# A change to a kernel

A Trainium2 kernel in Tile. Each change is traced through the code before it is run; then its result is given, and at the end why.

## The inputs

From the reference program:

~~~python
D_MODEL = 1024
BATCH = 1
SEQ = 256
DEPTH = 2
N_MIXERS = 2
N_ATTN_LAYERS = (DEPTH + 1) // 2
N_SSM_LAYERS = DEPTH // 2
D_FF = 2816
ATTN_HEADS = 16
ATTN_HEAD_DIM = 64
KV_RANK = 256
IDX_HEADS = 8
IDX_HEAD_DIM = 64
TOPK_MAX = 256
Q_BLOCK = 128
ATTN_Q_DIM = ATTN_HEADS * ATTN_HEAD_DIM
ATTN_IN = ATTN_Q_DIM + KV_RANK + IDX_HEADS * IDX_HEAD_DIM + IDX_HEAD_DIM + IDX_HEADS
SSM_INNER = 2 * D_MODEL
SSM_HEAD_DIM = 64
SSM_HEADS = SSM_INNER // SSM_HEAD_DIM
SSM_GROUPS = 4
SSM_STATE = 128
SSM_CONV = 4
SSM_CHUNK = 128
SSM_CONV_DIM = SSM_INNER + 2 * SSM_GROUPS * SSM_STATE
SSM_IN = SSM_INNER + SSM_CONV_DIM + SSM_HEADS
DEEPNORM_ALPHA = (2.0 * DEPTH) ** 0.25
DEEPNORM_BETA = (8.0 * DEPTH) ** -0.25
LN_EPS = 1e-5
RMS_EPS = 1e-6
kernel_name = 'hybrid_dsa_ssd_macaron_deepnorm'
~~~

The reference program's inputs, by name, type and shape:

~~~text
x: float32 [1, 256, 1024]
ln_g: float32 [2, 3, 1024]
ln_b: float32 [2, 3, 1024]
ffn1_w_in: float32 [2, 1024, 5632]
ffn1_w_out: float32 [2, 2816, 1024]
ffn2_w_in: float32 [2, 1024, 5632]
ffn2_w_out: float32 [2, 2816, 1024]
attn_w_in: float32 [1, 1024, 1864]
attn_kv_norm: float32 [1, 256]
attn_w_uk: float32 [1, 16, 64, 256]
attn_w_uv: float32 [1, 16, 256, 64]
attn_w_out: float32 [1, 1024, 1024]
ssm_w_in: float32 [1, 1024, 5152]
ssm_conv_w: float32 [1, 4, 3072]
ssm_conv_b: float32 [1, 3072]
ssm_dt_bias: float32 [1, 32]
ssm_a_log: float32 [1, 32]
ssm_d: float32 [1, 32]
ssm_norm_g: float32 [1, 2048]
ssm_w_out: float32 [1, 2048, 1024]
~~~

## The kernel

This version passes the check below. Parts that the changes do not touch are left out, as marked.

~~~python
from contextlib import ExitStack
import numpy as np
import concourse.bass as bass
import concourse.tile as tile
from concourse import mybir
from concourse._compat import with_exitstack
from concourse.masks import make_identity
F32 = mybir.dt.float32
F32R = mybir.dt.float32r
AF = mybir.ActivationFunctionType
ALU = mybir.AluOpType
AX = mybir.AxisListType
D = 1024
SEQ = 256
DEPTH = 2
DK = D // 128
FF = 2816
NJ = FF // 128
HEADS = 16
HD = 64
KVR = 256
IH = 8
TOPK = 64
INNER = 2048
SH = 32
SG = 4
ALPHA = (2.0 * DEPTH) ** 0.25
LN_EPS = 1e-5
RMS_EPS = 1e-6
MASKED = -1e30
TAKEN = -3e38
OQ, OC, OQI, OKI, OWI = 0, 1024, 1280, 1792, 1856
OZ, OXS, OB, OCC, ODT = 0, 2048, 4096, 4608, 5120
NA_ATTN = KVR + IH + HD
class Plan:
    def __init__(self):
        self.raws, self.forms = [], []
    def raw(self, a):
        self.raws.append(a)
        return len(self.raws) - 1
    def form(self, r):
        self.forms.append((r, None, False))
        return r
    def append(self, a):
        return self.form(self.raw(a))
    def sum(self, r, other, dma=False):
        self.forms.append((r, other, dma))
WIDE = 2
LAG = 6
FIRST = (8, 12, 16)
SEVEN = (4, 8, 12, 16)
MOST = 2500
def ffn_steps(seven):
    steps, j, o = [], 2 * WIDE, 0
    while j < NJ:
        kind, n = ('S', 4) if j in seven else ('R', 1)
        j += n
        outs = list(range(o, min(o + 4, max(o, j - LAG))))
        o += len(outs)
        steps.append((kind, j - n, outs))
    assert o == NJ - LAG, o
    return steps
def ffn_units(ws, wi, wo, wide, lag, seven, last=True):
    def colblk(c0):
        return wi[:, c0:c0 + 128]
    def ktile(blk):
        n = blk.shape[1]
        return blk.reshape(DK, 128, n).transpose(1, 0, 2)
    def out_unit(j):
        ws.append(wo[j * 128:(j + 1) * 128])
    for w in range(wide):
        j = 2 * w
        blk = np.concatenate([wi[:, j * 128:(j + 2) * 128], wi[:, FF + j * 128:FF + (j + 2) * 128]], axis=1)
        t = ktile(blk)
        for k in range(0, DK, 2):
            ws.append(t[:, k:k + 2].reshape(128, -1))
    def quarter(j, kh):
        blk = np.concatenate([wi[:, j * 128:(j + 2) * 128], wi[:, FF + j * 128:FF + (j + 2) * 128]], axis=1)
        t = ktile(blk)
        return [t[:, k:k + 2].reshape(128, -1) for k in (4 * kh, 4 * kh + 2)]
    for kind, j, outs in ffn_steps(seven):
        if kind == 'S':
            few = len(outs) < 4
            outs = [None] * (4 - len(outs)) + outs
            def out():
                o = outs.pop(0)
                if o is not None:
                    out_unit(o)
            b11 = [ws.append(a) for a in quarter(j, 0)]
            b12 = [ws.raw(a) for a in quarter(j + 2, 0)]
            for i in range(2):
                ws.sum(b11[i], b12[i])
            out()
            b22 = [ws.raw(a) for a in quarter(j + 2, 1)]
            if not few:
                for r in b22:
                    ws.form(r)
            for i in range(2):
                ws.sum(b11[i], b22[i])
            if few:
                for r in b22:
                    ws.form(r)
            out()
            for i in range(2):
                ws.sum(b12[i], b22[i], True)
            b21 = [ws.append(a) for a in quarter(j, 1)]
            out()
            for i in range(2):
                ws.sum(b11[i], b21[i], j < seven[-1] or last)
            out()
        else:
            ws.append(ktile(colblk(j * 128)).reshape(128, -1))
            ws.append(ktile(colblk(FF + j * 128)).reshape(128, -1))
            for o in outs:
                out_unit(o)
    for j in range(NJ - lag, NJ):
        out_unit(j)
def a_units(ws, blk, per):
    t = blk.reshape(DK, 128, -1).transpose(1, 0, 2)
    for k in range(0, DK, per):
        n = min(per, DK - k)
        ws.append(t[:, k:k + n].reshape(128, -1))
def b_units(ws, wi, c0, n):
    for c in range(c0, c0 + n * 128, 128):
        ws.append(wi[:, c:c + 128].reshape(DK, 128, 128).transpose(1, 0, 2).reshape(128, -1))
def attn_units(ws, wi, uk, uv, wo):
    blk = np.concatenate([wi[:, OC:OC + KVR], wi[:, OWI:OWI + IH], wi[:, OKI:OKI + HD]], axis=1)
    a_units(ws, blk, 3)
    a_units(ws, wi[:, OQI:OQI + 512], 2)
    b_units(ws, wi, OQ, 4)
    ukt = uk.transpose(2, 0, 1).reshape(KVR, HEADS * HD)
# ... lines 132 to 139 left out
    def zcol(g):
        return wi[:, OZ + g * 512:OZ + (g + 1) * 512]
    def out(g, k0, k1):
        for k in range(4 * g + k0, 4 * g + k1):
            ws.append(wo[k * 128:(k + 1) * 128])
    def xs(g, i0, i1):
        b_units(ws, wi, OXS + g * 512 + i0 * 128, i1 - i0)
# ... lines 147 to 160 left out
WARM = 3
FILL = 2
def all_units(v):
    ws = Plan()
    ffn_units(ws, v['ffn1_w_in'][0], v['ffn1_w_out'][0], WIDE, LAG, FIRST)
    attn_units(ws, v['attn_w_in'][0], v['attn_w_uk'][0], v['attn_w_uv'][0], v['attn_w_out'][0])
    ffn_units(ws, v['ffn2_w_in'][0], v['ffn2_w_out'][0], WIDE, LAG, SEVEN, False)
    ffn_units(ws, v['ffn1_w_in'][1], v['ffn1_w_out'][1], WIDE, LAG, SEVEN, False)
    ssd_units(ws, v['ssm_w_in'][0], v['ssm_w_out'][0])
    ffn_units(ws, v['ffn2_w_in'][1], v['ffn2_w_out'][1], WIDE, LAG, SEVEN, False)
    return ws
class Weights:
    def __init__(self, nc, raw_tile, split_pool, src, widths, forms, slots, raws):
        self.nc, self.raw_tile, self.sp, self.src = nc, raw_tile, split_pool, src
        self.widths, self.forms, self.slots, self.raws = widths, forms, slots, raws
# ... lines 176 to 194 left out
    def parts(self, u):
        w = self.widths[self.forms[u][0]]
        return [(0, w // 2), (w // 2, w // 2)] if u == 0 else [(0, w)]
    def load(self):
        r = self.loaded
        w = self.widths[r]
        t = self.raw_tile("raw")
        for c, n in self.parts(0) if r == 0 else [(0, w)]:
            self.nc.sync.dma_start(t[:, c:c + n], bass.AP(tensor=self.src.tensor, offset=self.offs[r] + c,
                                                          ap=[[w, 128], [1, n]]))
        self.raw[r] = t
        self.loaded += 1
    def used(self, r):
        self.uses[r] -= 1
        if not self.uses[r]:
            self.raw.pop(r)
            self.dead += 1
    def owe(self, cols):
        self.debt += cols
    def product(self):
        self.debt = max(self.debt - 2400, 0)
    def add(self, u):
        r, other, _ = self.forms[u]
        self.nc.gpsimd.dma_start(self.raw[r], self.raw[other], accum_op=ALU.add)
        self.used(other)
        self.added.add(u)
        self.adds.remove(u)
    def early(self):
        for u in self.adds[:8]:
            r, other, _ = self.forms[u]
            form, use = self.prior[u]
            if max(r, other) < self.loaded and max(form, -1) < self.made and form not in self.late \
                    and (use is None or use < self.summed):
                self.add(u)
    def sum(self):
        u = self.summed
        r, other, dma = self.forms[u]
        while self.loaded <= max(r, other or 0):
            self.load()
        if other is not None and u not in self.added:
            held = [i for i, v in enumerate(self.late) if self.forms[v][0] == r]
            if held:
# ... lines 237 to 244 left out
    def sums(self, ahead=2):
        self.early()
        while self.summed < min(self.n, self.made + ahead):
            u = self.summed
            form = self.prior[u][0]
            if self.forms[u][1] is not None and u not in self.added and (form >= self.made or form in self.late):
                return
            self.sum()
        self.early()
    def make(self, between=None):
# ... lines 255 to 260 left out
        h = self.sp.tile([128, 1024], F32R, name=f"wh{u}", tag="wh", bufs=self.slots)
        lo = self.sp.tile([128, 1024], F32R, name=f"wl{u}", tag="wl", bufs=self.slots)
# ... lines 263 to 282 left out
    def lows(self, keep=0):
        while len(self.late) > max(keep, 0):
            u = self.late.pop(0)
            h, lo = self.hl[u]
            r = self.forms[u][0]
            raw = self.raw[r]
            for c, n in self.parts(u):
                s = slice(c, c + n)
                if u in self.scale:
                    self.nc.vector.scalar_tensor_tensor(lo[:, s], raw[:, s], self.scale[u], h[:, s].bitcast(F32),
# ... lines 293 to 297 left out
    def prefetch(self):
        while self.loaded < self.nraw and self.loaded < self.dead + self.raws:
            self.load()
    def highs(self, n=1):
        while n and self.made < self.n and self.made < self.done + self.slots:
            self.make()
            n -= 1
    def pump(self, n=1, now=False, most=None, sums=True):
        now = now or not self.defer
        if not now:
            self.lows()
        while n and self.made < self.n and self.made < self.done + self.slots:
            if most is not None and self.debt > most and self.made > self.done + 5:
                break
            self.make()
# ... lines 313 to 317 left out
    def get(self, u):
        while self.made <= u:
            assert self.made < self.done + self.slots, (u, self.done)
            self.make()
        if u in self.late:
            self.lows(len(self.late) - 1 - self.late.index(u))
        return self.hl[u]
    def retire(self, upto):
        for u in [u for u in self.hl if u < upto]:
            self.free(u)
    def free(self, u):
        self.hl.pop(u)
        self.done += 1
def head_banks(n, per, base=0):
    return [[base + b + p + 2 * i for i in range(per)] for b in range(0, n, 2 * per) for p in range(2)]
def bcast_rows(ap, off, n):
    return bass.AP(tensor=ap.tensor, offset=ap.offset + off, ap=[[0, 128], [1, n]])
@with_exitstack
def trunk_kernel(ctx: ExitStack, tc: tile.TileContext, widths, forms, x, ln_g, ln_b, wts, kvg, convp,
                 dt_bias, a_log, d_skip, norm_g, out):
    nc = tc.nc
    SLOTS, RAWS = 10, 4
    consts = ctx.enter_context(tc.tile_pool(name="consts", bufs=1))
    ring = ctx.enter_context(tc.tile_pool(name="ring", bufs=1))
    wk = ctx.enter_context(tc.tile_pool(name="wk", bufs=1))
    dram = ctx.enter_context(tc.tile_pool(name="dram", bufs=1, space=bass.MemoryType.DRAM))
    psum = ctx.enter_context(tc.tile_pool(name="psum", bufs=1, space=bass.MemoryType.PSUM))
    ctx.enter_context(tc.manual_schedule())
    cnt = [0]
    def nm(s):
        cnt[0] += 1
        return f"{s}_{cnt[0]}"
    def f4(s):
        return wk.tile([128, 1024], F32, name=nm(s), tag="f4", bufs=12)
    def f2(s):
        return wk.tile([128, 512], F32, name=nm(s), tag="f2", bufs=9)
    def f1(s):
        return wk.tile([128, 256], F32, name=nm(s), tag="f1", bufs=6)
    def r2(s):
        return wk.tile([128, 512], F32R, name=nm(s), tag="r2", bufs=10)
    def tiny(s, n=32):
        return wk.tile([128, n], F32, name=nm(s), tag=f"tiny{n}", bufs=14 if n == 32 else 4)
    def consts_w(s):
        return wk.tile([128, 64], F32, name=nm(s), tag="sp" + s, bufs=1)
    def pmm():
        return psum.tile([128, 512], F32, name=nm("pmm"), tag="pmm", bufs=2)
    spare = [0]
    def pspare(n):
        spare[0] = (spare[0] + 1) % (n + 2)
        if spare[0] < 2:
            return pmm()
        a, b = divmod(spare[0] - 2, 2)
        return psum.tile([128, 512], F32, name=nm("psp"), tag=f"acc{a}{b}", bufs=1)
    def ptr():
        return psum.tile([128, 512], F32, name=nm("ptr"), tag="ptr", bufs=2)
    W = Weights(nc, f4, ring, wts, widths, forms, SLOTS, RAWS)
    xs_ = [consts.tile([128, D], F32, name=f"x{t}") for t in range(2)]
    def load_x(eng, t, hf):
        c = slice(hf * 512, (hf + 1) * 512)
        eng.dma_start(xs_[t][:, c], x[0, t * 128:(t + 1) * 128, c])
    for t in range(2):
        load_x(nc.scalar, t, 0)
    for _ in range(2):
# ... lines 381 to 383 left out
    for _ in range(2):
        W.load()
    half = consts.tile([128, 1], F32, name="half")
    nc.vector.memset(half, 0.5)
    nc.scalar.activation(half, half, AF.Silu)
    ident = consts.tile([128, 128], F32, name="ident")
    make_identity(nc, ident)
    warm = ptr()
    def warm_up(n):
        for i in range(n):
            nc.tensor.transpose(warm[:, (i % 4) * 128:(i % 4 + 1) * 128], ident, ident)
    warm_up(10)
    tri = consts.tile([128, 128], F32, name="tri")
# ... lines 397 to 399 left out
    after = consts.tile([128, 128], F32, name="after")
    nc.gpsimd.memset(after, 1.0)
    nc.gpsimd.affine_select(after, after, pattern=[[-1, 128]], compare_op=ALU.is_gt, fill=0.0,
                            base=0, channel_multiplier=1)
    cbias = consts.tile([128, 128], F32, name="cbias")
# ... lines 405 to 407 left out
    mhalf = consts.tile([128, 1], F32, name="mhalf")
    nc.gpsimd.memset(mhalf, -0.5)
    kvg_sb = consts.tile([128, 2], F32, name="kvg_sb")
    nc.gpsimd.dma_start(kvg_sb, kvg)
    convp_sb = consts.tile([128, 5, 24], F32, name="convp_sb")
    nc.gpsimd.dma_start(convp_sb, convp)
    dtb = consts.tile([128, SH], F32, name="dtb")
    nc.gpsimd.dma_start(dtb, bcast_rows(dt_bias, 0, SH))
    al = consts.tile([128, SH], F32, name="al")
    nc.gpsimd.dma_start(al, bcast_rows(a_log, 0, SH))
    ng_sb = consts.tile([128, 16], F32, name="ng_sb")
    nc.gpsimd.dma_start(ng_sb, norm_g)
    dsk = consts.tile([128, SH], F32, name="dsk")
    nc.gpsimd.dma_start(dsk, bcast_rows(d_skip, 0, SH))
    def rsqrt_pool(src):
        n = src.shape[1]
        o = tiny("rs")
        nc.gpsimd.tensor_tensor(o[:, :n], src, mhalf.to_broadcast([128, n]) if n > 1 else mhalf, op=ALU.pow)
        return o[:, :n]
    def split_psum(H, L, ps):
        nc.scalar.copy(H, ps)
        nc.vector.tensor_sub(L, ps, H.bitcast(F32))
    def mm3(ps, lh, ll, rh, rl, first, last, on=False):
        nc.tensor.matmul(ps, lh, rh, start=first, stop=False, skip_group_check=on)
        nc.tensor.matmul(ps, lh, rl, start=False, stop=False, skip_group_check=on)
        nc.tensor.matmul(ps, ll, rh, start=False, stop=last, skip_group_check=on)
    class XT:
        def __init__(self, ff=False):
            self.ff, self.ps, self.forms = ff, {}, {}
            self.HL = wk.tile([128, DK, 2 * SEQ], F32R, name=nm("xT"), tag="xT", bufs=1)
            self.H, self.L = self.HL[:, :, :SEQ], self.HL[:, :, SEQ:]
        def fill(self, t, hfs=(0, 1)):
            for hf in hfs:
                if self.ff:
                    ps = self.ps[t, hf] = psum.tile([128, 512], F32, name=nm("pxT"), tag=f"acc{t}{hf}", bufs=1)
                else:
                    ps = ptr()
                for i in range(4):
                    k = 4 * hf + i
                    nc.tensor.transpose(ps[:, i * 128:(i + 1) * 128], xs_[t][:, k * 128:(k + 1) * 128], ident)
                sl = (slice(None), slice(4 * hf, 4 * hf + 4), slice(t * 128, (t + 1) * 128))
                split_psum(self.H[sl], self.L[sl], ps.rearrange("p (k t) -> p k t", k=4))
        def sums(self, i):
# ... lines 451 to 453 left out
            def high(name, o):
                self.forms[name] = [wk.tile([128, 512], F32R, name=nm("xf"), tag="f2", bufs=9) for _ in range(2)]
                nc.scalar.copy(self.forms[name][0], o)
            def low(name, o):
                nc.vector.tensor_sub(self.forms[name][1], o, self.forms[name][0].bitcast(F32))
# ... lines 459 to 479 left out
        def side(self, name):
            if name in self.forms:
                H, L = self.forms[name]
                return lambda k: (H[:, k * 128:(k + 1) * 128], L[:, k * 128:(k + 1) * 128])
            t, c = int(name[1]) - 1, int(name[2]) - 1
            sl = slice(t * 128, (t + 1) * 128)
            return lambda k: (self.H[:, 4 * c + k, sl], self.L[:, 4 * c + k, sl])
    def load_ln(i):
        g, b = f4("lng"), f4("lnb")
        nc.gpsimd.dma_start(g, bcast_rows(ln_g, i * D, D))
        nc.gpsimd.dma_start(b, bcast_rows(ln_b, i * D, D))
        return g, b
    def layernorm(t, acc, c, gb, store=False, rest=None, mid=None, pre=None):
# ... lines 493 to 495 left out
        def add(c0, c1, a):
            nc.vector.scalar_tensor_tensor(x_[:, c0:c1], a, c / ALPHA, x_[:, c0:c1], op0=ALU.mult, op1=ALU.add)
        w = D // 2 if rest is None else D // 4
        n = D // w
        for i in range(n):
            if i * w % 512 == 0:
                add(i * w, i * w + 512, acc[i * w // 512])
            if rest is not None and i == n - 1:
                add(i * w, D, rest)
            if pre and i == n - 1:
                pre()
            nc.vector.bn_stats(st[:, i * 6:i * 6 + 6], x_[:, i * w:(i + 1) * w])
# ... lines 508 to 511 left out
        if mid:
            mid()
        hs = [slice(0, 512), slice(512, D)]
        def center(sl):
            nc.vector.scalar_tensor_tensor(x_[:, sl], x_[:, sl], mv[:, 0:1], g[:, sl],
                                           op0=ALU.subtract, op1=ALU.mult)
        def scale(sl):
            nc.vector.scalar_tensor_tensor(x_[:, sl], x_[:, sl], rstd, b[:, sl], op0=ALU.mult, op1=ALU.add)
            if store:
                nc.sync.dma_start(out[0, t * 128:(t + 1) * 128, sl], x_[:, sl])
        if store:
            for sl in hs:
                center(sl)
            for sl in hs if rest is None else [hs[0], slice(512, 768), slice(768, D)]:
                scale(sl)
        else:
            for sl in hs:
                center(sl)
                scale(sl)
    def accs(only=None):
        return {t: [psum.tile([128, 512], F32, name=nm("acc"), tag=f"acc{t}{h}", bufs=1) for h in range(2)]
                for t in range(2) if only in (None, t)}
    def proj_a(ps, xT, t, u0, n, per, retire, k0=0, k1=DK):
        for k in range(k0, k1):
            H, L = W.get(u0 + k // per)
            c = (k % per) * n
            sl = slice(t * 128, (t + 1) * 128)
            mm3(ps, xT.H[:, k, sl], xT.L[:, k, sl], H[:, c:c + n], L[:, c:c + n], k == 0, k == DK - 1)
            if retire and (k % per == per - 1 or k == DK - 1):
                W.retire(u0 + k // per + 1)
    def proj_b(ps, xT, u, retire=True):
        H, L = W.get(u)
        for k in range(DK):
            c = slice(k * 128, (k + 1) * 128)
            mm3(ps, H[:, c], L[:, c], xT.H[:, k, :], xT.L[:, k, :], k == 0, k == DK - 1)
        if retire:
            W.retire(u + 1)
    def proj_w(ps, xT, u):
        H, L = W.get(u)
        for k in range(DK):
            nc.tensor.matmul(ps, H[:, k * 128:(k + 1) * 128], xT.HL[:, k, :], start=k == 0, stop=False)
        for k in range(DK):
            nc.tensor.matmul(ps[:, :SEQ], L[:, k * 128:(k + 1) * 128], xT.H[:, k, :], start=False, stop=k == DK - 1)
        W.retire(u + 1)
    def out_k(acc, t, lh, ll, u, first, last):
        H, L = W.get(u)
        for hf in range(2):
            c = slice(hf * 512, (hf + 1) * 512)
            mm3(acc[t][hf], lh, ll, H[:, c], L[:, c], first, last)
    def tail(acc, c, gb, ks, u, lhs, first, last, hook=None, early=0, ff=False):
        n = len(ks)
        nxt = None
        m = 0 if last else n - 3
        order = [[(i, hf) for hf in range(2) for i in range(n)],
                 [(i, hf) for i in range(m) for hf in range(2)] + [(i, hf) for hf in range(2) for i in range(m, n)]]
        W.highs(8)
        W.lows()
        for t in range(2):
            for s, (i, hf) in enumerate(order[t]):
                if s == n and not t and hook:
                    hook()
                if s == n + FILL and t and not last:
                    nxt = XT(ff)
                    nxt.fill(0)
                H, L = W.get(u + i)
                if t and hf and last:
                    continue
                cs = slice(hf * 512, (hf + 1) * 512)
                mm3(acc[t][hf], *lhs(ks[i], t), H[:, cs], L[:, cs], first and i == 0, i == n - 1)
                if t and hf:
                    W.free(u + i)
                    if s < 2 * n - 2:
                        W.highs()
                        if s < n + FILL - early:
                            W.lows()
            rest = None
            if t and last:
                rest = pmm()[:, :256]
                for q, ps in enumerate((acc[t][1][:, :256], rest)):
                    ws = slice(512 + q * 256, 768 + q * 256)
                    for i, k in enumerate(ks):
                        H, L = W.get(u + i)
                        mm3(ps, *lhs(k, t), H[:, ws], L[:, ws], q == 1 and i == 0, i == n - 1)
            if t:
                W.lows(len(W.late) - 2)
            layernorm(t, acc[t], c, gb, last, rest, (lambda: W.lows(len(W.late) - 1)) if t and not last else None)
            if not t:
                W.highs(8)
                W.lows()
        return nxt
    def ffn(xT, u0, ln_i, first=False, last=False, ff=False, seven_at=SEVEN):
        W.raws = 7
        W.defer = False
        W.debt = 0
        u = u0
        hH, hL = {}, {}
        for w in range(WIDE):
            hH[w], hL[w] = r2("hH"), r2("hL")
        queue = []
        def later(f, d=1):
            while len(queue) < d:
                queue.append([])
            queue[d - 1].append(f)
        def items():
            for f in queue.pop(0) if queue else []:
                f()
        after = []
        def step(n=2, sums=True):
            items()
            W.pump(n, most=MOST, sums=sums)
            while after:
                after.pop(0)()
        ready = {}
        def tr(w):
            pt = psum.tile([128, 512], F32, name=nm("pht"), tag=f"acc1{w}", bufs=1) if w < WIDE else ptr()
            for t in range(2):
                h = ready.pop((t, w))
                for i in range(2):
                    nc.tensor.transpose(pt[:, i * 256 + t * 128:i * 256 + (t + 1) * 128], h[:, i * 128:(i + 1) * 128],
                                        ident)
            nc.scalar.copy(hH[w], pt)
            return lambda: nc.vector.tensor_sub(hL[w], pt, hH[w].bitcast(F32))
        def glu(t, w, c, sil=None):
            g, h = (c[:, :256], c[:, 256:]) if sil is None else (sil, f1("h"))
            nc.scalar.activation(g, c[:, :256], AF.Silu)
            def mul():
                nc.vector.tensor_mul(h, c[:, 256:], g)
                W.owe(800)
                ready[t, w] = h
                if (1 - t, w) in ready:
                    if w >= WIDE and w % 2 == 0:
                        later(lambda: later(lambda f=tr(w): after.append(f)), 2)
                    else:
                        later(lambda: later(tr(w)), 5 - 2 * w if w < WIDE and not first else 2)
            later(mul)
        def wide(t, w, ps, k0, k1):
            proj_a(ps, xT, t, u + 4 * w, 512, 2, t == 1, k0, k1)
        if first:
            W.make(between=lambda: xT.fill(0, [0]))
            warm_up(WARM)
            xT.fill(1, [0])
            for w in range(WIDE):
                ps = [ptr(), ptr()] if w else [pmm(), pmm()]
                for k in range(0, DK, 2):
                    for t in range(2):
                        if (w, k, t) == (0, 0, 1):
                            W.pump(1, now=True)
                        if (w, k) == (0, 2):
                            xT.fill(t, [1])
                            W.pump(1 + 2 * t, now=True)
                        if (w, k, t) == (0, 4, 1):
                            W.pump(3, now=True)
                        wide(t, w, ps[t], k, k + 2)
                    if w:
                        items()
                        W.pump(1, now=True)
                for t in range(2):
                    glu(t, w, ps[t], f1("sil"))
                if not w:
                    for i in range(8):
                        later(lambda i=i: xT.sums(i), 1 + i)
        else:
            for t in range(2):
                for w in range(WIDE):
                    ps = pmm()
                    if t:
                        for k in range(0, DK, 2):
                            wide(t, w, ps, k, k + 2)
                            if k % 4:
                                W.product()
                            if k + 2 < DK:
                                step(1)
                            W.defer = True
                    else:
                        wide(t, w, ps, 0, 5)
                        items()
                        if w == WIDE - 1:
                            W.lows()
                            xT.fill(1)
                            for i in range(8):
                                later(lambda i=i: xT.sums(i), 1 + i // 2)
                        wide(t, w, ps, 5, DK)
                        items()
                    glu(t, w, ps, f1("sil"))
                    if t:
                        step(1)
        W.defer = True
        u += 4 * WIDE
        acc = {}
        def lhs(j, t):
            s = slice((j % 2) * 256 + t * 128, (j % 2) * 256 + (t + 1) * 128)
            return hH[j // 2][:, s], hL[j // 2][:, s]
        def out_pieces(jjs):
            nonlocal u
            for jj in jjs:
                if not acc:
                    acc.update(accs())
                for t in range(2):
                    out_k(acc, t, *lhs(jj, t), u, jj == 0, False)
                W.product()
                u += 1
                W.retire(u)
                step()
        def product(ps, name, first):
            nonlocal u
            side = xT.side(name)
            for k in range(4):
                H, L = W.get(u + k // 2)
                c = slice((k % 2) * 512, (k % 2 + 1) * 512)
                mm3(ps, *side(k), H[:, c], L[:, c], first and not k, k == 3, not first)
            u += 2
            W.product()
            W.retire(u)
        def one(j):
            nonlocal u
            bank = pmm if j % 2 == 0 else ptr
            if j % 2 == 0:
                hH[j // 2], hL[j // 2] = r2("hH"), r2("hL")
            H, L = [a[j // 2][:, (j % 2) * 256:(j % 2 + 1) * 256] for a in (hH, hL)]
            g, h = f1("gate"), f1("h")
            def half(o):
                nonlocal u
                ps = bank()
                proj_w(ps, xT, u)
                W.product()
                u += 1
                nc.scalar.copy(o, ps[:, SEQ:])
                return lambda: nc.vector.tensor_add(o, ps[:, :SEQ], o)
            def mul():
                nc.vector.tensor_mul(h, h, g)
                W.owe(1400)
                later(lambda: nc.scalar.copy(H, h))
                later(lambda: nc.vector.tensor_sub(L, h, H.bitcast(F32)), 2)
            later(half(g))
            step()
            later(lambda: nc.scalar.activation(g, g, AF.Silu))
            later(half(h))
            later(mul, 2)
            step()
        def seven(j, outs):
            few = len(outs) < 4
            outs = [None] * (4 - len(outs)) + outs
            def out():
                o = outs.pop(0)
                if o is not None:
                    out_pieces([o])
            w = j // 2
            for i in (w, w + 1):
                hH[i], hL[i] = r2("hH"), r2("hL")
            X, Y, Z = pmm(), ptr() if few else pmm(), None
            c1, c2 = f4("c1"), f4("c2")
            p1, u2, u3, y5 = c1[:, :512], c1[:, 512:], c2[:, :512], c2[:, 512:]
            def c12():
                nc.vector.tensor_sub(u2, Y, u2)
                W.owe(600)
                later(lambda: glu(0, w + 1, u2))
            def c22():
                nc.vector.tensor_sub(y5, y5, u3)
                W.owe(600)
                later(lambda: glu(1, w + 1, y5))
            def c11():
                nc.vector.tensor_add(p1, Z, p1)
                W.owe(600)
                later(lambda: glu(0, w, p1))
            product(X, "A11", True)
            product(Y, "Q1", True)
            nc.scalar.copy(p1, X)
            nc.scalar.copy(y5, Y)
            step(4)
            out()
            if few:
                product(X, "S2", False)
                nc.scalar.copy(u2, X)
                step()
            product(Y, "Q4", False)
            if few:
                later(c12)
            step()
            if not few:
                product(X, "S2", False)
                nc.scalar.copy(u2, X)
                later(c12)
                step(sums=j < seven_at[-1])
            out()
            product(X, "S3", False)
            nc.scalar.copy(u3, X)
            later(c22)
            step()
            Z = ptr()
            product(Z, "A12", True)
            later(c11)
            step()
            out()
            product(X, "A22", False)
            glu(1, w, X, f1("sil"))
            step()
            out()
        for kind, j, outs in ffn_steps(seven_at):
            W.raws = 9 if j < 18 else 7
            if kind == 'S':
                seven(j, outs)
            else:
                one(j)
                out_pieces(outs)
        while queue:
            items()
        while after:
            after.pop(0)()
        gb = load_ln(ln_i)
        return u + LAG, tail(acc, 0.5, gb, list(range(NJ - LAG, NJ)), u, lhs, False, last, ff=ff)
    def attention(xT, u, ln_i):
        kiT = f1("kiT")
        cT = [r2("cT") for _ in range(2)]
        qiT = f4("qiT")
        lt, ki, qs, ss = {}, {}, {}, {}
        uq = u + 3
        def latent(t):
            ps = pmm()
            proj_a(ps[:, :NA_ATTN], xT, t, u, NA_ATTN, 3, t == 1)
            lt[t] = f2("lt")
            nc.scalar.copy(lt[t][:, :NA_ATTN], ps[:, :NA_ATTN])
            sq = f1("sq")
            ss[t] = tiny("ss")
            nc.scalar.activation(sq, lt[t][:, :KVR], AF.Square, accum_out=ss[t][:, 0:1])
        def latent_norm(t):
            nc.vector.tensor_scalar(ss[t][:, 1:2], ss[t][:, 0:1], 1.0 / KVR, RMS_EPS, op0=ALU.mult, op1=ALU.add)
            rc = rsqrt_pool(ss[t][:, 1:2])
            ki[t] = f1("ki")
            nc.vector.tensor_copy(ki[t][:, :128].rearrange("p (a d) -> p a d", a=2),
                                  lt[t][:, KVR + IH:NA_ATTN][:, None, :].to_broadcast([128, 2, HD]))
            wi = lt[t][:, KVR:KVR + IH]
            nc.vector.tensor_scalar(wi, wi, IH ** -0.5, None, op0=ALU.mult)
            nc.vector.tensor_scalar(lt[t][:, :KVR], lt[t][:, :KVR], rc, None, op0=ALU.mult)
        def qi_wide(t, k0, k1, ps):
            proj_a(ps, xT, t, uq, 512, 2, t == 1, k0, k1)
            if k1 == DK:
                qs[t] = f2("qs")
                nc.scalar.copy(qs[t], ps)
        def latent_tr(t):
            ts_ = slice(t * 128, (t + 1) * 128)
            pt = ptr()
            for i in range(2):
                nc.tensor.transpose(pt[:, i * 128:(i + 1) * 128], lt[t][:, i * 128:(i + 1) * 128], ident)
            nc.tensor.transpose(pt[:, 256:384], ki[t][:, :128], ident)
            cf = f1("cf")
            for i in range(2):
                nc.vector.tensor_scalar(cf[:, i * 128:(i + 1) * 128], pt[:, i * 128:(i + 1) * 128],
                                        kvg_sb[:, i:i + 1], None, op0=ALU.mult)
            nc.vector.tensor_copy(kiT[:, ts_], pt[:, 256:384])
            cv = [c.rearrange("p (r s) -> p r s", r=2)[:, :, ts_] for c in cT]
            cfv = cf.rearrange("p (r s) -> p r s", r=2)
            nc.scalar.copy(cv[0], cfv)
            nc.vector.tensor_sub(cv[1], cfv, cv[0].bitcast(F32))
        def qi_tr(t):
            pt = ptr()
            for i in range(4):
                nc.tensor.transpose(pt[:, i * 128:(i + 1) * 128], qs[t][:, i * 128:(i + 1) * 128], ident)
            nc.scalar.copy(qiT.rearrange("p (k t) -> p k t", k=4)[:, :, t * 128:(t + 1) * 128],
                           pt.rearrange("p (k t) -> p k t", k=4))
        latent(0)
        ps = pmm()
        qi_wide(0, 0, 7, ps)
        xT.fill(1)
        latent_norm(0)
        qi_wide(0, 7, DK, ps)
        latent(1)
        latent_tr(0)
        W.raws = 4
        W.defer = True
        W.pump(3)
        ps = pmm()
        qi_wide(1, 0, 4, ps)
        qi_tr(0)
        latent_norm(1)
        W.pump(2)
        qi_wide(1, 4, DK, ps)
        u = uq + 4
        qT = [f4("qT") for _ in range(2)]
        qv = [q.rearrange("p (k t) -> p k t", k=4) for q in qT]
        mb, score = {}, {}
        def score_pair(t, b):
            nk = 128 * (t + 1)
            per = 512 // nk
            if not b:
                score[t] = f1("sc")
            hss = head_banks(IH, per)[2 * b:2 * b + 2]
            ps = [ptr(), ptr()]
            for i in range(per):
                for q in range(2):
# ... lines 901 to 923 left out
        def topk(t, r0, r1):
            nk = 128 * (t + 1)
            sc = score[t]
            for r in range(r0, r1):
                m8 = tiny("m8")
                nc.vector.max(out=m8[:, :8], in_=sc[:, :nk])
                nc.vector.match_replace(out=sc[:, :nk], in_to_replace=m8[:, :8], in_values=sc[:, :nk],
                                        imm_value=TAKEN)
            if r1 == TOPK // 8:
                m = mb[t] = f1("mb")
                nc.vector.tensor_scalar(m[:, :nk], sc[:, :nk], -2e38, MASKED, op0=ALU.is_gt, op1=ALU.mult)
                nc.vector.tensor_add(m[:, nk - 128:nk], m[:, nk - 128:nk], cbias)
# ... lines 936 to 939 left out
        def q_tile(i):
            ps = pspare(2)
            uu = u + i if i < 4 else u + 4 + i
            proj_b(ps[:, :256], xT, uu, False)
            nc.scalar.copy(qv[i // 4][:, i % 4, :], ps[:, :256])
            W.free(uu)
            W.pump(2 if i < 4 else 1)
        def k_pair(m2):
            ps = pspare(2)
            for i in range(2):
                m = 2 * m2 + i
                for r in range(2):
                    H, L = W.get(uk + r)
                    c = slice(m * 128, (m + 1) * 128)
                    rs = slice(r * 256, (r + 1) * 256)
                    mm3(ps[:, i * 256:(i + 1) * 256], H[:, c], L[:, c], cT[0][:, rs], cT[1][:, rs], r == 0, r == 1)
            nc.scalar.copy(kT[m2 // 2][:, (m2 % 2) * 512:(m2 % 2 + 1) * 512], ps)
        def v_half(t, hf):
            ps = pspare(2)
            c = slice(hf * 512, (hf + 1) * 512)
            for r in range(2):
                H, L = W.get(uv + r)
                s = slice(r * 256 + t * 128, r * 256 + (t + 1) * 128)
                mm3(ps, cT[0][:, s], cT[1][:, s], H[:, c], L[:, c], r == 0, r == 1)
            nc.scalar.copy(v[t][:, c], ps)
# ... lines 965 to 967 left out
        def pair_heads(t, hf, b):
            return head_banks(8, 512 // (128 * (t + 1)), 8 * hf)[2 * b:2 * b + 2]
        def logits(t, hf, b, now=True):
            hss = pair_heads(t, hf, b)
            nk, per = 128 * (t + 1), len(hss[0])
            bank = pmm if t else lambda: pspare(2)
            ps = [bank(), bank()]
            for i in range(per):
                for q in range(2):
# ... lines 977 to 984 left out
            for q in range(2):
                for i, h in enumerate(hss[q]):
                    c = slice(i * nk, (i + 1) * nk)
                    nc.vector.tensor_tensor_reduce(out=lg[q][:, c], in0=ps[q][:, c], in1=mb[t][:, :nk],
                                                   scale=-(HD ** -0.5), scalar=3e38, op0=ALU.add, op1=ALU.min,
# ... lines 990 to 993 left out
        def exps(t, hs, lg, mx):
            nk = 128 * (t + 1)
            for i, h in enumerate(hs):
                c = slice(i * nk, (i + 1) * nk)
                nc.scalar.activation(lg[:, c], lg[:, c], AF.Exp, bias=mx[:, h:h + 1], scale=-1.0,
                                     accum_out=sums[t][:, h:h + 1])
        def normalise(t, hf, b):
            hss = pair_heads(t, hf, b)
            nk = 128 * (t + 1)
            s = slice(hss[0][0], hss[1][-1] + 1)
            nc.vector.reciprocal(rsum[t][:, s], sums[t][:, s])
            for q in range(2):
                for i, h in enumerate(hss[q]):
                    c = slice(i * nk, (i + 1) * nk)
                    nc.vector.tensor_scalar(lgs[t, hf, b][q][:, c], lgs[t, hf, b][q][:, c], rsum[t][:, h:h + 1], None,
                                            op0=ALU.mult)
        def p_tr(t, hf, b):
            pTs[t, hf, b] = []
            for lg in lgs.pop((t, hf, b)):
                pt = ptr()
                for i in range(4):
                    nc.tensor.transpose(pt[:, i * 128:(i + 1) * 128], lg[:, i * 128:(i + 1) * 128], ident)
                pT = f2("pT")
                nc.scalar.copy(pT, pt)
                pTs[t, hf, b].append(pT)
        def pv(t, hf, b):
            hss = pair_heads(t, hf, b)
            if not b:
                po[t, hf] = psum.tile([128, 512], F32, name=nm("po"), tag=f"acc1{hf}", bufs=1)
            pT = pTs.pop((t, hf, b))
            for i in range(len(hss[0])):
                for kt in range(t + 1):
# ... lines 1026 to 1031 left out
        def o_split(t, hf):
            oT[t, hf] = (r2("oH"), r2("oL"))
            split_psum(*oT[t, hf], po[t, hf])
        def lhs(k, t):
            s = slice((k % 4) * 128, (k % 4 + 1) * 128)
            H, L = oT[t, k // 4]
            return H[:, s], L[:, s]
        def out_part(k, hf, t):
            if not acc:
                acc.update(accs(0))
            H, L = W.get(uo + k)
            cs = slice(hf * 512, (hf + 1) * 512)
            mm3(acc[t][hf], *lhs(k, t), H[:, cs], L[:, cs], k == 0, k == 7)
        def out_both(k, t):
            for hf in range(2):
                out_part(k, hf, t)
# ... lines 1048 to 1124 left out
        acc[1] = [psum.tile([128, 512], F32, name=nm("acc"), tag="acc10", bufs=1)]
# ... lines 1126 to 1131 left out
        acc[1].append(psum.tile([128, 512], F32, name=nm("acc"), tag="acc11", bufs=1))
# ... lines 1133 to 1137 left out
        for hf in range(2):
            for k in range(4, 8):
                if hf and k == 4:
                    W.lows(len(W.late) - 1)
                    nxt = XT(True)
# ... lines 1143 to 1151 left out
    def ssd(xT, u, ln_i):
# ... lines 1153 to 1156 left out
        scr = dram.tile([2, SH, 128], F32, name="scr")
# ... lines 1158 to 1160 left out
        def soft_a():
            for t in range(2):
                v = dtr[:, t * 32:(t + 1) * 32]
                p.tensor_add(v, v, dtb)
            p.tensor_scalar(ab, dtr, 0.0, None, op0=ALU.min)
            p.tensor_scalar(dt, dtr, 0.0, None, op0=ALU.max)
            p.tensor_sub(ab, ab, dt)
# ... lines 1168 to 1185 left out
        def cumsums():
            pt = ptr()
            for t in range(2):
                v = adt[:, t * 32:(t + 1) * 32]
                nc.tensor.matmul(pt[:, t * 32:(t + 1) * 32], tri, v, start=True, stop=True)
                nc.tensor.matmul(pt[:32, 128 + t * 128:256 + t * 128], v, tri, start=True, stop=True)
            nc.tensor.matmul(pt[:, 64:96], after, adt[:, :32], start=True, stop=True)
            nc.scalar.activation(dend, pt[:, 64:96], AF.Exp)
            nc.scalar.activation(eacs, pt[:, 32:64], AF.Exp)
# ... lines 1195 to 1208 left out
        def z0(t, c):
            if not t and not c:
                zs[0] = f4("zs")
            ps = pspare(4)
            proj_a(ps[:, :272], xT, t, u + 3 * c, 272, 3, False)
            if t:
                for i in range(3):
                    W.free(u + 3 * c + i)
            if c == 0:
                nc.scalar.copy(dtr[:, t * 32:(t + 1) * 32], ps[:, :32])
                return lambda: nc.scalar.activation(zs[0][:, t * 512:t * 512 + 240], ps[:, 32:272], AF.Silu)
            return lambda: nc.scalar.activation(zs[0][:, t * 512 + 240:t * 512 + 512], ps[:, :272], AF.Silu)
        zps, turn = {}, [2]
        def xbank():
            turn[0] += 1
            return psum.tile([128, 512], F32, name=nm("pxs"), tag=("acc00", "acc01", "acc10")[turn[0] % 3], bufs=1)
        def z_half(g, t, i, uu):
            if not i:
                zps[t] = ptr() if t and g == 1 else pmm()
            ps = zps[t]
            for k in range(4 * i, 4 * i + 4):
                H, L = W.get(uu + k // 2)
                c = slice((k % 2) * 512, (k % 2 + 1) * 512)
                sl = slice(t * 128, (t + 1) * 128)
                mm3(ps, xT.H[:, k, sl], xT.L[:, k, sl], H[:, c], L[:, c], k == 0, k == DK - 1)
                if t and k % 2:
                    W.free(uu + k // 2)
            if i:
# ... lines 1237 to 1240 left out
        def decay_load(t, g):
            M[t, g] = f4("M")
            nc.gpsimd.dma_start(M[t, g], scr[t:t + 1, g * 8:(g + 1) * 8, :].rearrange("o h l -> o (h l)")
                                .to_broadcast([128, 1024]))
        bT, cTt = f4("bT"), f4("cTt")
        late = []
        def flush():
            while late:
                nc.scalar.activation(*late.pop(0), AF.Silu)
        def conv(ps, i, out_t):
            w = convp_sb
            a = f1("cv")
            nc.scalar.activation(a, ps[:, :256], AF.Identity, bias=w[:, 4, i:i + 1], scale=w[:, 3, i:i + 1])
            flush()
            for s in range(1, 4):
                nc.vector.scalar_tensor_tensor(a[:, s:], ps[:, :256 - s], w[:, 3 - s, i:i + 1], a[:, s:],
                                               op0=ALU.mult, op1=ALU.add)
            late.append((out_t, a))
        def bc_tile(i):
            ps = xbank()
            proj_b(ps[:, :256], xT, u + 10 + i, False)
            W.free(u + 10 + i)
            dst = bT if i < 4 else cTt
            conv(ps, 16 + i, dst[:, (i % 4) * 256:(i % 4 + 1) * 256])
            W.pump(1 + i % 2)
        cbm = f4("cbm")
        cbx = f2("cbx")
        def cb_cross():
            pt = pspare(4)
            for g in range(SG):
                nc.tensor.matmul(pt[:, g * 128:(g + 1) * 128], bT[:, g * 256:g * 256 + 128],
                                 cTt[:, g * 256 + 128:g * 256 + 256], start=True, stop=True)
            nc.scalar.copy(cbx, pt)
        def cb(t):
            pt = pspare(4)
            for g in range(SG):
                c = slice(g * 256 + t * 128, g * 256 + (t + 1) * 128)
                nc.tensor.matmul(pt[:, g * 128:(g + 1) * 128], bT[:, c], cTt[:, c], start=True, stop=True)
            nc.vector.tensor_mul(cbm[:, t * 512:(t + 1) * 512].rearrange("p (g l) -> p g l", g=SG),
                                 pt.rearrange("p (g l) -> p g l", g=SG),
                                 tri[:, None, :].to_broadcast([128, SG, 128]))
        acc = {}
        def hv(ap):
            return ap.rearrange("p (h d) -> p h d", h=8)
        def hb(ap, g):
            return ap[:, g * 8:(g + 1) * 8][:, :, None].to_broadcast([128, 8, 64])
        def decay_seg(t, g, on_act=False):
            m = M[t, g]
            for h in range(8):
                hs = slice(h * 128, (h + 1) * 128)
                a = acs[t][:, g * 8 + h:g * 8 + h + 1]
                if on_act:
                    nc.scalar.activation(m[:, hs], m[:, hs], AF.Relu, bias=a, scale=-1.0)
                else:
                    nc.vector.tensor_scalar(m[:, hs], m[:, hs], a, 0.0, op0=ALU.subtract, op1=ALU.min)
        def decay_exp(t, g, on_act=False):
            nc.scalar.activation(M[t, g], M[t, g], AF.Exp, scale=-1.0 if on_act else 1.0)
        def decay_cb(t, g):
            mv = M[t, g].rearrange("p (h l) -> p h l", h=8)
            nc.vector.tensor_mul(mv, mv, cbm[:, None, t * 512 + g * 128:t * 512 + (g + 1) * 128]
                                 .to_broadcast([128, 8, 128]))
        yT = {}
        y, xd, xe, ss = {}, {}, {}, {}
        def x_tok(t, g):
            if t:
                pt = ptr()
            elif g < 3:
                pt = psum.tile([128, 512], F32, name=nm("pxt"), tag="acc11", bufs=1)
            else:
                pt = pmm()
            for i in range(4):
                nc.tensor.transpose(pt[:, i * 128:(i + 1) * 128], xsT[g][i][:, t * 128:(t + 1) * 128], ident)
            y[t], xd[t] = f2("xdt"), f2("xtok")
            nc.vector.tensor_mul(hv(y[t]), hv(pt), hb(dt[:, t * 32:(t + 1) * 32], g))
            nc.vector.tensor_mul(hv(xd[t]), hv(pt), hb(dsk, g))
        def x_end(g):
            xe[g] = f2("xe")
            nc.vector.tensor_mul(hv(xe[g]), hv(y[0]), hb(dend, g))
        def diag(t, g):
            m = M.pop((t, g))
            py = ptr()
            for h in range(8):
                nc.tensor.matmul(py[:, h * 64:(h + 1) * 64], m[:, h * 128:(h + 1) * 128],
                                 y[t][:, h * 64:(h + 1) * 64], start=True, stop=True)
            return py
        def carry(g):
            po = psum.tile([128, 512], F32, name=nm("po"), tag="acc11", bufs=1) if g < 2 else pmm()
            nc.tensor.matmul(po, cbx[:, g * 128:(g + 1) * 128], xe[g], start=True, stop=True)
            nc.vector.tensor_mul(hv(xe[g]), hv(po), hb(eacs, g))
            nc.vector.tensor_add(xd[1], xd[1], xe[g])
        def gate(t, g, py):
            nc.vector.tensor_add(y[t], py, xd[t])
            nc.vector.tensor_mul(y[t], y[t], zs[g][:, t * 512:(t + 1) * 512])
        def square(t):
            ss[t] = tiny("ss")
            nc.scalar.activation(xd[t], y[t], AF.Square, accum_out=ss[t][:, 0:1])
        def root(t):
            nc.vector.tensor_scalar(ss[t][:, 1:2], ss[t][:, 0:1], 1.0 / 512, RMS_EPS, op0=ALU.mult, op1=ALU.add)
            ss[t] = rsqrt_pool(ss[t][:, 1:2])
        def norm(t):
            nc.scalar.activation(y[t], y[t], AF.Copy, scale=ss[t])
        def y_tr(t, g):
            pt = ptr()
            for i in range(4):
                nc.tensor.transpose(pt[:, i * 128:(i + 1) * 128], y[t][:, i * 128:(i + 1) * 128], ident)
            yT[g, t] = (r2("yH"), r2("yL"))
            split_psum(*yT[g, t], pt)
        def xs_tile(g, i, uu):
            if not i:
                xsT[g] = []
            ps = xbank() if g < 3 else pmm()
            proj_b(ps[:, :256], xT, uu, False)
            W.free(uu)
            o = wk.tile([128, 256], F32, name=nm("xsT"), tag="xsT", bufs=5)
            conv(ps, g * 4 + i, o)
            xsT[g].append(o)
            W.pump(1)
        def out_piece(k, uu):
            if not acc:
                acc.update(accs())
            for t in range(2):
                H, L = yT[k // 4, t]
                s = slice(k % 4 * 128, (k % 4 + 1) * 128)
                out_k(acc, t, H[:, s], L[:, s], uu, k == 0, False)
            W.free(uu)
            W.pump(1)
# ... lines 1367 to 1408 left out
        py = {}
# ... lines 1410 to 1463 left out
        def late_y():
            y_tr(1, 3)
        def lhs(k, t):
            H, L = yT[k // 4, t]
            s = slice(k % 4 * 128, (k % 4 + 1) * 128)
            return H[:, s], L[:, s]
        gb = load_ln(ln_i)
        return u + 6, tail(acc, 1.0, gb, list(range(10, 16)), u, lhs, False, False, late_y, ff=True)
    xT = XT(True)
    u, xT = ffn(xT, 0, 0, first=True, seven_at=FIRST)
    u, xT = attention(xT, u, 1)
    u, xT = ffn(xT, u, 2, ff=True)
    u, xT = ffn(xT, u, 3)
    u, xT = ssd(xT, u, 4)
    u, _ = ffn(xT, u, 5, last=True)
    assert u == W.n, (u, W.n)
_ARGS = ['x', 'ln_g', 'ln_b', 'wts', 'kvg', 'convp', 'dt_bias', 'a_log', 'd_skip', 'norm_g']
def kernel(**inputs):
# ... lines 1482 to 1498 left out
    for name in _ARGS:
        a = np.ascontiguousarray(host[name])
        arrays[f"in_{name}_dram"] = a
        args.append(nc.dram_tensor(f"in_{name}_dram", a.shape, _mybir.dt.from_np(a.dtype),
                                   kind="ExternalInput").ap())
    args.append(nc.dram_tensor("out_0_dram", (1, SEQ, D), _mybir.dt.from_np(np.dtype('float32')),
# ... lines 1505 to 1510 left out
~~~

## The check

Each version is built for the chip and then run in the instruction-level simulator with its race detector on. The run must end, and the outputs must be finite and agree with the reference within bounds. A version can fail by a data race, a semaphore race, a deadlock, NaN or inf, wrong values, a read of memory that it has not written, or a refusal by the build. The simulator fills memory that was never written with NaN and refuses most reads of bytes that still belong to an earlier tile. Tile gives a tile its slot at its first write; tiles of one tag take their slots in the order in which the code first writes them, while other ready work may be reordered; a deadlock over slots is found when the kernel is built.

## Change 1, to the kernel above

~~~diff
--- before.py
+++ after.py
@@ -47,7 +47,7 @@
         self.forms.append((r, other, dma))
 WIDE = 2
 LAG = 6
-FIRST = (8, 12, 16)
+FIRST = (5, 9, 13, 17)
 SEVEN = (4, 8, 12, 16)
 MOST = 2500
 def ffn_steps(seven):
@@ -605,8 +605,12 @@
         W.debt = 0
         u = u0
         hH, hL = {}, {}
-        for w in range(WIDE):
-            hH[w], hL[w] = r2("hH"), r2("hL")
+        odd = seven_at[0] % 2
+        def place(j):
+            return divmod(j if j < 2 * WIDE else j + odd, 2)
+        def room(w):
+            if w not in hH:
+                hH[w], hL[w] = r2("hH"), r2("hL")
         queue = []
         def later(f, d=1):
             while len(queue) < d:
@@ -623,6 +627,7 @@
                 after.pop(0)()
         ready = {}
         def tr(w):
+            room(w)
             pt = psum.tile([128, 512], F32, name=nm("pht"), tag=f"acc1{w}", bufs=1) if w < WIDE else ptr()
             for t in range(2):
                 h = ready.pop((t, w))
@@ -639,7 +644,7 @@
                 W.owe(800)
                 ready[t, w] = h
                 if (1 - t, w) in ready:
-                    if w >= WIDE and w % 2 == 0:
+                    if w >= WIDE and (w - place(seven_at[0])[0]) % 2 == 0:
                         later(lambda: later(lambda f=tr(w): after.append(f)), 2)
                     else:
                         later(lambda: later(tr(w)), 5 - 2 * w if w < WIDE and not first else 2)
@@ -699,8 +704,9 @@
         u += 4 * WIDE
         acc = {}
         def lhs(j, t):
-            s = slice((j % 2) * 256 + t * 128, (j % 2) * 256 + (t + 1) * 128)
-            return hH[j // 2][:, s], hL[j // 2][:, s]
+            w, i = place(j)
+            s = slice(i * 256 + t * 128, i * 256 + (t + 1) * 128)
+            return hH[w][:, s], hL[w][:, s]
         def out_pieces(jjs):
             nonlocal u
             for jj in jjs:
@@ -725,9 +731,9 @@
         def one(j):
             nonlocal u
             bank = pmm if j % 2 == 0 else ptr
-            if j % 2 == 0:
-                hH[j // 2], hL[j // 2] = r2("hH"), r2("hL")
-            H, L = [a[j // 2][:, (j % 2) * 256:(j % 2 + 1) * 256] for a in (hH, hL)]
+            w, i = place(j)
+            room(w)
+            H, L = [a[w][:, i * 256:(i + 1) * 256] for a in (hH, hL)]
             g, h = f1("gate"), f1("h")
             def half(o):
                 nonlocal u
@@ -755,9 +761,7 @@
                 o = outs.pop(0)
                 if o is not None:
                     out_pieces([o])
-            w = j // 2
-            for i in (w, w + 1):
-                hH[i], hL[i] = r2("hH"), r2("hL")
+            w, _ = place(j)
             X, Y, Z = pmm(), ptr() if few else pmm(), None
             c1, c2 = f4("c1"), f4("c2")
             p1, u2, u3, y5 = c1[:, :512], c1[:, 512:], c2[:, :512], c2[:, 512:]
@@ -813,10 +817,10 @@
             else:
                 one(j)
                 out_pieces(outs)
-        while queue:
+        while queue or after:
+            while after:
+                after.pop(0)()
             items()
-        while after:
-            after.pop(0)()
         gb = load_ln(ln_i)
         return u + LAG, tail(acc, 0.5, gb, list(range(NJ - LAG, NJ)), u, lhs, False, last, ff=ff)
     def attention(xT, u, ln_i):
~~~

### Trace

1. Hunks in order.
- `FIRST = (5, 9, 13, 17)`: step list and weight plan of the first `ffn`.
- `place`, `room`: `hH`/`hL` index map, lazy `r2` tiles (bufs 10).
- `room(w)` in `tr`: creates the tiles at first use.
- `glu` parity: picks the `after` branch.
- `lhs`, `one`, `seven`: index through `place`.
- Drain loop: `after` runs before each `items()`.

2. Does `ffn_steps(FIRST)` meet its assert? Each row gives `outs` up to `min(o+4, max(o, j-6))`, with j already advanced.
- R4: j=5, none.
- S5: j=9, [0,1,2].
- S9: j=13, [3..6].
- S13: j=17, [7..10].
- S17: j=21, [11..14].
- R21: j=22, [15].

o=16=NJ-LAG, so the assert holds. `ffn_units` and `ffn` walk the same list and pad `few` alike; each S uses seven two-unit products on both sides.

3. Is `place` consistent? odd=1. j0..3 map to w0,1. j4 maps to (2,1), j5,6 to w3, j7,8 to w4, on to j19,20 at w10 and j21 at (11,0). `seven(5)` takes w=3: `quarter(5)` holds blocks 5,6 and `quarter(7)` blocks 7,8 for `glu(.., w+1, ..)`. `tr` writes block i at `i * 256 + t * 128`, which `lhs` reads. Columns 0:256 of w2 and 256:512 of w11 stay unwritten, and `lhs` reads only (2,1) and (11,0) there. For `SEVEN`, odd=0, `place` is the old `j // 2`, and the parity `(w-2)%2` equals `w%2`. In the first `ffn`, w=3,5,7,9 take the `after` branch, the lower pair as before.

4. `tr(w)` timing. In `later(lambda: later(tr(w)), d)` the transposes and `copy(hH[w], pt)` are traced d steps after the second `mul`, and the `hL` subtraction one step after that. `hH[w]` exists as a key only from then on.

Number the `step()` calls after the wide phase s1, s2, and so on. Before s1, the w=1 loop calls `items()` four times: `mul` of w0 at the first, `tr(0)` at the third (d=2, as `first`), `hL[0]` at the fourth. `glu(t, 1)` queues `mul` for s1, so `tr(1)` runs at s3 and `hL[1]` at s4.

5. `one(4)`: s1, s2. `mul` has delay 2 after s1, so it runs at s3, `copy(H, h)` at s4, and L at s5. `room(2)` is called before `room(1)`, but slots come at first write: hH1 s3, hL1 s4, hH2 s4, hL2 s5.

6. S5, few, outs [None,0,1,2].
- s3 `step(4)`; s4 after S2; s5 after Q4 (`c12`).
- out0 reads w0, complete; s6 `glu(0,4)`.
- S3, s7 (`c22`, `mul`); A12, s8 (`c11`, `glu(1,4)`).
- out1, s9 (`glu(0,3)`, `mul(1,4)`, `tr(4)` due s11).
- A22, `glu(1,3)`, s10 (both `mul` of w3, `tr(3)` due s12).
- out2 reads hH1/hL1, written s3/s4; s11 `tr(4)`.

7. S9, outs [3,4,5,6].
- s12: `hL[4]`, then `tr(3)` (the default `f=tr(w)` is evaluated as the inner lambda is built).
- out3 reads w1; s13 appends f and runs it after the pump, so `hL[3]` is written.
- s14, s15 (`c12`); out4 reads (2,1), written s4/s5; s16.
- s17, s18; out5 reads w3, written s12/s13; s19.
- s20; out6; s21 `tr(6)`.

S13: `tr(5)` s22, `hL[5]` s23, s31 `tr(8)`; its outs 7,8 read w4, and 9,10 read w5 after s28. S17: `tr(7)` s32, s41 `tr(10)`; out11 reads w6, out13 reads w7. Every read follows its write.

8. End. `one(21)`: s42 (`hL[10]`, `tr(9)`), s43 (`hL[9]`), out15 reads w8, s44 `mul`. The drain then runs `copy(H, h)` and the L subtraction. `tail` reads j16..21, that is w8..w11, all written. For `SEVEN`, `after` items appended in the last `items()` still run, since the loop tests `queue or after`.

9. `r2` slots, ten. Write order by pair: w0, w1, w2, w4, w3, w6, w5, w8, w7, w10, w9, w11; each pair fits if the pair five earlier is dead.
- w6 (s21): w0, dead after out1.
- w5 (s22): w1, whose last reader out3 is traced after s22? Correction: out3 belongs to S9, after s12, so w1 is long dead.
- w8 (s31): w2, dead after out4.
- w7 (s32): w4, dead after out8 in S13.
- w10 (s41): w3, dead.
- w9 (s42): w6, dead after out12.
- w11 (drain): w5, dead.

At most five pairs are live: at s12, w1..w4; at the drain, w8..w11 with w7 dead after out14. No write waits on a later reader.

10. PSUM. `ptr` and `pmm` have two slots each.
- `one(4)` uses `pmm` twice; `half(h)`'s add is traced at s2, before S5's `X = pmm()` is written.
- `tr(1)` uses tag `acc11` at s3, last read at s4; `accs()` is first written at out0, after s5. `acc10` was released at `hL[0]`.
- S5: Y on `ptr`, last read `c12` s5; Z read at s8; `tr(4)` s11, read s12; `tr(3)` s12, read s13; next Z after s17.
- `one(21)` uses `ptr`: pt10 written s41, g's tile written before s42 into Z's old slot, `tr(9)` at s42 takes pt10's slot after `hL[10]`, which precedes it in the queue. h's tile follows g's add at s42. Queue order at s42 is `hL[10]`, `tr(9)`, `half(g)`, all traced before h's matmuls, so the slot is free.

`product(X, "S2", False)` accumulates with `start=False` on X, which owns its bank; PSUM in the Trainium skill says `first_mm` clears bits only in the bank written, so Y's start leaves X alone.

11. Are the `xT` forms ready? `xT.sums(i)` is queued with delay 1+i after w0. Four `items()` run sums 0..3, s1 sums4, s2 sums5, s3 sums6, s4 sums7. S5 traces `"A11"` and `"Q1"` before s3, `"S2"` after s3, `"Q4"` after s4, `"S3"` after s6. Before the change the first S came after eight or more steps. If the high or low of Q1 came at sums6 or 7, or S2's low at sums7, `side` would raise or read an unwritten tile. `sums` is left out, so its order cannot be checked. In the non-first path the delay `1 + i // 2` finishes all eight within the t=1 steps.

12. `f1`, six slots. Around s1..s5: `sil` and `h` for (0,1) and (1,1), plus g and h of `one(4)`, six tiles. w0's `h` tiles were freed by `tr(0)`. In `seven`, `glu` without `sil` works in c1/c2, and the next `f1` pair comes at s10. At `one(21)`: h(1,9), its `sil`, g, h, four tiles. It fits.

13. `f4`, twelve slots, with `W.raws` 9 for j<18. S17 now runs with 9 raws beside its c1/c2 and S13's, whose last reader is `tr(7)` at s32; S9/S13 had that overlap in `SEVEN` with 9 raws, a nominal 13. `prefetch` bounds it by `dead + raws`, but where it is called and how `make`, `sum` and `pump` use it is left out. The DMA flag `j < seven[-1] or last` is True throughout, with `last` at its default.

14. Weighing. The printed lines give a matching plan and index map, writes before reads for `hH`/`hL`, and no slot cycle. The riskiest new access on printed lines is `lhs(5)` reading `hL[3]`, closed by `after.pop(0)()` at s13, ahead of out5 after s18. Open on unseen lines: the readiness of Q1 and S2 at S5, and the `f4` count. A pass is forecast, with moderate confidence.

Verdict before the run: it passes the check (chance of passing: 62 in 100).

### Result

The version deadlocked.

~~~text
DeadlockException: Deadlock detected!
Tile ptr_171_1573 (needed by I-1574, InstMatmult from kernel.py::635) is waiting for a slot of tag 'ptr' of pool 'psum' (bufs=2); all of that tag's slots are held by ptr_161_1534, ptr_168_1553.
Tile lnb_175_1632 (needed by I-1634, InstDMACopy from kernel.py::490) is waiting for a slot of tag 'f4' of pool 'wk' (bufs=12); all of that tag's slots are held by c1_137_1272, lng_174_1631, raw_149_1415, raw_150_1436, raw_152_1461, raw_153_1463, raw_154_1487, raw_155_1489, raw_158_1512, raw_162_1542, raw_163_1544, raw_173_1624.
If the tiles on a line above must be live at the same time, raise bufs= for their tag or give some of them another tag.
  line 1510, in kernel: with _tile.TileContext(nc) as tc:
~~~

## Trying a fix

`ptr_171` is the bank of `tr(9)`; `ptr_161` is that of `tr(10)`, `ptr_168` that of `half(g)` in `one(21)`. The call for `tr(9)` was queued for s42 at s40, the `hL[10]` subtraction only at s41, so `tr(9)` comes first, contrary to step 10. `hH[9]` then precedes `hL[10]` in the `r2` first writes: `hL[10]` waits for `tr(9)`, which waits for `ptr_161`, which `hL[10]` must release. `ptr_168` is read later still. The `lnb_175` line likely follows: `tr(9)` reads `c1_137`, and stalled VectorE work holds raws. `FIRST` put the odd-numbered `one(21)`, hence `ptr`, straight after a seven. It needs another bank; both `pmm` slots are free by s40. `one(4)` must stay on `pmm`, since the second wide pair holds both `ptr` slots.

~~~diff
--- before.py
+++ after.py
@@ -731,5 +731,5 @@
         def one(j):
             nonlocal u
-            bank = pmm if j % 2 == 0 else ptr
+            bank = pmm if odd or j % 2 == 0 else ptr
             w, i = place(j)
             room(w)
~~~

`one(21)` writes its two products into the banks of X and Y, last read at s40 and earlier. `tr(9)` then takes Z's old `ptr` slot beside `ptr_161`, so `hH[9]` and `hL[10]` can be written in turn. For `SEVEN` nothing changes. Nine raws with `lng` and `lnb` make eleven of twelve `f4` slots once `c1_137` is released. The left-out order of `xT.sums` before the early S5 remains the main risk, though tracing reached the end; a pass is likelier than not. Chance of passing: 80 in 100.

The patched version passed the check.

The run confirms that moving `one(21)` to `pmm` removes both waits, the `f4` one being a consequence; the patched version was not run on a chip. It cures the fault for the check and keeps the whole change. It gives up some freedom: the products of `one(21)` now wait for the last reads of `X` and `Y`. Queuing `tr(9)` after the `hL[10]` subtraction would be another place. The forecast's "Nine raws" counts by `dead` at trace time; the message lists ten, and ten with `lng` and `lnb` fill all twelve `f4` slots, not eleven, once `c1_137` is released. That `lnb` follows from stalled lows, and the `xT.sums` risk, rested on left-out lines.

## Why change 1 failed

Each tag's first writes keep code order, as the check states, so a bank's release traced after another tile's first write can end up behind it. With `bufs=2`, the two banks whose last reads are traced after `tr(9)` leave no `ptr` slot. For `ptr_168` that last read is the gate's `tensor_add`, which is not a first write; that it too stayed behind `tr(9)` is taken from the message, not from the rule on first writes. In the passing kernel the `one` after the last `seven` is `one(20)`, on `pmm`, so the lower `tr` found `Z`'s slot free.

On a chip. The build stops while the instructions are being ordered, so no program exists and nothing reaches a chip.

The trace in hindsight. Step 10 reached the place and closed it on a reversed order: "`tr(9)` at s42 takes pt10's slot after `hL[10]`, which precedes it in the queue". It did not ask when each entry was appended, though `queue[d - 1].append(f)` keeps that order. It had already placed the gate's tile in `Z`'s slot, so both slots were held at `tr(9)`.

The same reversal stands in step 7 ("s12: `hL[4]`, then `tr(3)`") and step 8 ("s42 (`hL[10]`, `tr(9)`)"). At s12, s22 and s32 it costs nothing, since the `seven` traced there takes `X` and `Y` from `pmm`. Step 9's "Write order by pair" is false for the same reason: `hH[3]` is first written before `hL[4]`, and `hH[9]` before `hL[10]`, so these pairs interleave, and the second interleaving is part of the deadlock. Step 14's "no slot cycle" rests on the reversal and is false. Step 13 also misnames the blocks of `SEVEN`, which are S4, S8, S12 and S16, not S9/S13; nothing follows from that slip. The open points of steps 11 and 13 raised no fault in the patched version, which passed the check.

To carry over. When a change shifts which block follows which in a kernel with deferred callbacks, order each step's list by the moment every entry was appended. Then count the live tiles of each two-slot PSUM tag at every first write, especially where a bank is picked by index parity.
